# A change to a kernel

A Trainium2 kernel in raw Bass. Each change is traced through the code before it is run; then its result is given, and at the end why.

## The inputs

From the reference program:

~~~python
D_MODEL = 1024
BATCH = 1
SEQ = 512
DEPTH = 2
CHUNK = 64
N_MIXERS = 2
EPS = 1e-6
RET_HEADS = 4
RET_QK_DIM = D_MODEL // RET_HEADS
RET_V_DIM = 2 * D_MODEL // RET_HEADS
RET_QK_WIDTH = RET_HEADS * RET_QK_DIM
RET_WIDTH = RET_HEADS * RET_V_DIM
ROPE_BASE = 10000.0
ATT_HEADS = 16
ATT_HEAD_DIM = 2 * D_MODEL // ATT_HEADS
ATT_WIDTH = ATT_HEADS * ATT_HEAD_DIM
LEFT_CHUNKS = 8
BAND = (LEFT_CHUNKS + 1) * CHUNK
MAX_REL = 2 * CHUNK
N_RET_LAYERS = (DEPTH + 1) // 2
N_ATT_LAYERS = DEPTH // 2
DEPTH_2 = 1
D_MIX = 1024
GDN_HEADS = 4
GDN_HEAD_DIM = 128
GDN_WIDTH = 512
GDN_CONV = 4
GDN_CHUNK = 64
DSA_HEADS = 4
DSA_HEAD_DIM = 64
DSA_WIDTH = 256
DSA_Q_RANK = 256
DSA_KV_RANK = 128
IDX_HEADS = 4
IDX_DIM = 64
DSA_TOPK_MAX = 256
Q_BLOCK = 128
CONV_CH = 256
CONV_WIDTH = 31
MEM_LEN = 256
XA_HEADS = 4
XA_HEAD_DIM = 128
XA_WIDTH = 512
D_FF = 4 * D_MODEL
N_IN = 3 * GDN_WIDTH + GDN_WIDTH + 2 * GDN_HEADS + DSA_Q_RANK + DSA_KV_RANK + IDX_DIM + IDX_HEADS + 2 * CONV_CH
def setup_inputs(seed=0):
    out = dict(first_inputs(seed))
    for name, value in second_inputs(seed + 1).items():
        if name != "x":
            out[name + "_2"] = value
    return out
def setup_inputs(seed=0):
    import zlib
    import numpy as np
    out = dict(_drawn_inputs(seed))
    spreads = {}
    factors = {'att_q_g': 6.611,
     'att_k_g': 7.118,
     'norm_mix_2': 3.734,
     'gdn_norm_2': 8.0,
     'dsa_q_norm_2': 8.0,
     'dsa_k_norm_2': 8.0,
     'conv_dw_b_2': 6.028,
     'conv_ln_g_2': 28.724,
     'conv_ln_b_2': 22.474,
     'norm_mem_2': 8.0,
     'norm_cross_2': 8.0,
     'xa_q_norm_2': 8.0,
     'xa_k_norm_2': 8.0,
     'norm_mlp_2': 12.751}
    for name, (base, spread) in spreads.items():
        noise = np.random.default_rng([zlib.crc32(name.encode()), seed]).standard_normal(out[name].shape)
        drawn = base * np.exp(spread * noise) if base else spread * noise
        out[name] = __import__('jax').numpy.asarray(drawn.astype(out[name].dtype))
    for name, factor in factors.items():
        out[name] = (out[name] * factor).astype(out[name].dtype)
    return out
~~~

## The kernel

This version passes the check below. Parts that the changes do not touch are left out, as marked.

~~~python
from contextlib import ExitStack
import numpy as np
import concourse.bass as bass
from concourse import mybir
ALU = mybir.AluOpType
ACT = mybir.ActivationFunctionType
AX = mybir.AxisListType
F32 = mybir.dt.float32
F32R = mybir.dt.float32r
I32 = mybir.dt.int32
P = 128
D = 1024
S = 512
KT = D // P
NT = S // P
# ... lines 16 to 19 left out
AH, AD = 16, 128
# ... lines 21 to 42 left out
UNITS = [
    ("ret", RH * 12), ("ret_out", 16), ("att", AH // 2 * 8), ("att_out", 16),
# ... lines 45 to 64 left out
class Steps:
# ... lines 66 to 68 left out
    def done(self, name=None):
        self.count += 1
        if name is not None:
            self.marks[name] = (self.count, self.loop)
        return self.sem, 1
# ... lines 74 to 80 left out
    def at(self, name, i=None):
        value, loop = self.known.get(name, (1, None))
        if loop is None:
            return self.sem, value
        per, start, first = self.known["loop " + loop]
        return self.sem, (i - first) * per + value
    def last(self):
        if self.loop is None:
            return self.sem, self.count
        per, start, first = self.known.get("loop " + self.loop, (0, 0, 0))
        return self.sem, (self.i - self.first) * per + self.count
    def after(self, name, turns):
        value, loop = self.known.get(name, (1, None))
        per, start, first = self.known.get("loop " + str(loop), (0, 0, 0))
        return self.sem, (turns - 1) * per + value
def build(nc, ins, out, known):
    ctx = ExitStack()
    with ctx:
        def sb(name, shape, dt=F32, where=ctx):
            return where.enter_context(nc.sbuf_tensor(name, shape, dt))
        def sem(name):
            return ctx.enter_context(nc.semaphore(name))
# ... lines 103 to 133 left out
        acc = [ctx.enter_context(nc.psum_tensor(f"acc{b}", [P, S], F32)) for b in range(2)]
        sc = [ctx.enter_context(nc.psum_tensor(f"sc{b}", [P, S], F32)) for b in range(2)]
        ob = [ctx.enter_context(nc.psum_tensor(f"ob{b}", [P, S], F32)) for b in range(2)]
# ... lines 137 to 151 left out
        PE = Steps(sem("tensor_steps"), known.get("PE", {}))
        AC = Steps(sem("scalar_steps"), known.get("AC", {}))
        V = Steps(sem("vector_steps"), known.get("V", {}))
        G = Steps(sem("gpsimd_steps"), known.get("G", {}))
        VG = Steps(sem("gate_sums"), known.get("VG", {}))
        PA = Steps(sem("ada_products"), known.get("PA", {}))
# ... lines 158 to 160 left out
        def at(name, shape, offset, dt=F32):
            size = 4
            for n in shape[1:]:
                size *= n
            assert offset + size <= REGION, (name, offset + size)
            return nc.alloc_sbuf_tensor_at(name, shape, dt, offset=region + offset)
        KB = 1024
        Yh = at("Yh", [P, 16, S], 0, F32R)
        Yl = at("Yl", [P, 16, S], 32 * KB, F32R)
        W = 64 * KB
        ada_w0 = [at(f"ada_w0{n}", [P, KT, S], n * 16 * KB) for n in range(4)]
        ADA_PART = [(1, 0), (0, 0), (1, 4), (0, 4)]
        ada_g0 = at("ada_g0", [P, KT, D], 0)
        x_tok = at("x_tok", [P, NT, D], W)
        ada_accg = at("ada_accg", [P, D], W + 39 * KB)
        ada_acc1 = at("ada_acc1", [P, 3 * D], W)
        ada_w1 = at("ada_w1", [P, 2, 3 * D], W + 12 * KB)
        q_ = at("ret_q", [P, 2, S], W)
        k_ = at("ret_k", [P, 2, S], W + 4 * KB)
        v_ = at("ret_v", [P, NT, RV], W + 8 * KB)
        s_ = at("ret_gate", [P, 4, S], W + 16 * KB)
        t_ = at("ret_scores", [P, 10 * P], W + 24 * KB)
        tmp = at("ret_tmp", [P, 2, S], W + 29 * KB)
        dec = at("ret_decay", [P, S], W + 33 * KB)
        cos_ = at("cos", [P, S], W + 35 * KB)
        sin_ = at("sin", [P, S], W + 37 * KB)
        ang = at("ang", [P, S], W + 24 * KB)
        pos = at("pos", [P, S], W + 26 * KB, I32)
        o_ = [q_[:, 0, :], q_[:, 1, :], k_[:, 0, :], k_[:, 1, :]]
        aq = at("att_q", [P, 2, S], W)
        ak = at("att_k", [P, 2, S], W + 4 * KB)
# ... lines 192 to 198 stand in the diff
        ph = at("mix_first_high", [P, KT, S], W, F32R)
        pl = at("mix_first_low", [P, KT, S], W + 16 * KB, F32R)
        Mh = at("Mh", [P, KT, S], 0, F32R)
# ... lines 202 to 256 left out
        fsq = at("mlp_squares", [P, KT, S], W)
        fscale = at("mlp_scale", [P, S], W + 16 * KB)
# ... lines 259 to 284 left out
        KOFF = [0, 512, 896, 1152]
# ... lines 286 to 293 left out
        def product(e, bank, u, c, rhs_high, rhs_low, start=True, stop=True, k1=KT, inputs=None, late=None, hook=None):
            s = c % RING
            e.wait_ge(split_done, u + 1)
            for k in range(k1):
                if inputs is not None:
                    e.wait_ge(*V.at(f"{inputs}h{k}"))
                if late is not None and late[0] == k:
                    e.wait_ge(*late[1])
# ... lines 302 to 307 left out
                if hook is not None:
                    hook(k)
        def feat(e, bank, u, c, inputs=None):
# ... lines 311 to 331 left out
        def tok(e, u, c, tag, free, lh=hh, ll=hl, tiles=NT, between=None, banks=acc):
# ... lines 333 to 335 left out
            for t in range(tiles):
# ... lines 337 to 344 left out
                if t == tiles - 1:
# ... lines 346 to 404 left out
        def norm_vector(e, tag, g, bias=None, xin=None, normed=None, hhi=None, hlo=None, n=S):
            xin, normed, hhi, hlo = (xT, hn, hh, hl) if xin is None else (xin, normed, hhi, hlo)
            e.wait_ge(*PE.at(f"{tag}bc"))
            def rest(k):
                e.wait_ge(*AC.at(f"{tag}hi{k}"))
                x, high = normed[:, k, :], hhi[:, k, :].bitcast(F32)
                if bias is None:
                    e.tensor_tensor(hlo[:, k, :], x, high, ALU.subtract).then_inc(*V.done(f"{tag}h{k}"))
                else:
                    e.scalar_tensor_tensor(out=hlo[:, k, :], in0=x, scalar=bias(k), in1=high,
                                           op0=ALU.add, op1=ALU.subtract).then_inc(*V.done(f"{tag}h{k}"))
# ... lines 416 to 431 left out
        def out_squares(e, tag, turns, tiles, before=None):
            with e.Fori(0, turns) as i:
# ... lines 434 to 436 left out
                for b in range(tiles):
                    e.wait_ge(*V.at(f"{tag}x{b}", i))
                    e.activation(sq[:, b % 2, :].unsqueeze(1), xT[:, bass.ds(i * tiles + b, 1), :], ACT.Square)\
# ... lines 440 to 452 left out
        def flat_low(e, tag, j, g):
            e.wait_ge(*AC.at(f"{tag}hi{j}"))
            e.scalar_tensor_tensor(out=hl[:, j, :], in0=xT[:, j, :], scalar=sm(g, j, 1), in1=hh[:, j, :].bitcast(F32),
                                   op0=ALU.mult, op1=ALU.subtract).then_inc(*V.done(f"{tag}h{j}"))
        def out_tensor(e, tag, free, ready, gaps=None, between=None):
            c = U[tag]
            def turn(i):
                for half in range(2):
                    for b in range(2):
# ... lines 462 to 465 left out
                        product(e, ob[b], c + i * 4 + 2 * half + b, c + 2 * half + b,
                                lambda k: Yh[:, 8 * half + k, :], lambda k: Yl[:, 8 * half + k, :],
                                start=(half == 0), stop=(half == 1),
                                hook=None if between is None else lambda k: between(i, half, b, k))
# ... lines 470 to 498 left out
        def gate_sum(e, k):
            for half in range(2):
                c = slice(half * S, (half + 1) * S)
                x, o = ada_g0[:, k, c], sc[half][:, :] if k < KT - 1 else ada_accg[:, c]
                if k == 0:
                    step(e, e.tensor_scalar(o, x, cond[:, 0, 0:1], None, ALU.mult), VG)
                else:
                    step(e, e.scalar_tensor_tensor(out=o, in0=x, scalar=cond[:, 0, k:k + 1], in1=sc[half][:, :],
# ... lines 507 to 515 left out
        def _(e):
# ... lines 517 to 523 left out
            def load_ada0(n):
                part, k0 = ADA_PART[n]
                for j in range(KT // 2):
                    e.dma_start(ada_w0[n][:, 2 * j:2 * j + 2, :],
                                rows(ins["ada_w"][0], 2 * j, 2 * j + 2, part * D + k0 * P, S)).then_inc(ada_in[n][j], 16)
# ... lines 529 to 534 left out
            def load_ret(i, js):
                for j in js:
                    part, width, tile = columns_of[j]
                    c = U["ret"] + j
                    load(c + i * 12, c, i, rows(w, 0, KT, first[part] + i * width + tile * P))
# ... lines 540 to 557 left out
            with e.Fori(0, AH // 2) as i:
                for j in range(8):
                    c = U["att"] + j
                    load(c + i * 8, c, i, rows(w1, 0, KT, (j // 2) * AH * AD + (i * 2 + j % 2) * AD))
# ... lines 562 to 591 left out
        def _(e):
            def split(s, turn, k1=KT):
# ... lines 594 to 600 left out
                for k0 in range(0, k1, KT // 2):
                    low = e.tensor_tensor(wl[:, s, k0:k0 + KT // 2, :], raw[:, s, k0:k0 + KT // 2, :],
                                          wh[:, s, k0:k0 + KT // 2, :].bitcast(F32), ALU.subtract)
# ... lines 604 to 618 left out
            def split_low(u, half):
                s, k0 = u % RING, half * KT // 2
                e.wait_ge(high_done, u + 1)
                low = e.tensor_tensor(wl[:, s, k0:k0 + KT // 2, :], raw[:, s, k0:k0 + KT // 2, :],
                                      wh[:, s, k0:k0 + KT // 2, :].bitcast(F32), ALU.subtract)
# ... lines 624 to 644 left out
            def first_inverse(t):
                e.tensor_tensor(gTT[:, t, :, :], every(ident), gM0[t // 2][:, t % 2, :, :], ALU.subtract)\
# ... lines 647 to 672 left out
        def _(e):
# ... lines 674 to 692 left out
            def ada_rows(n):
                e.wait_ge(*PA.at(f"rows{n}"))
                e.wait_ge(*(PA.at(f"cols{n - 2}") if n >= 2 else AC.at(f"n0ss{NT - 1}")))
                e.activation(sq[:, n % 2, :], sc[n % 2][:, :], ACT.Copy).then_inc(*AC.done(f"rows{n}"))
# ... lines 697 to 711 left out
            with e.Fori(0, RH) as i:
# ... lines 713 to 732 left out
                for n in range(4):
# ... lines 734 to 736 left out
                    e.activation((dg if n == 0 else sc[n % 2])[:, :], ob[n % 2][:, :], ACT.Square)\
# ... lines 738 to 782 left out
                    e.wait_ge(*PE.at(f"{t}cols{j - 2}", i))
                e.activation(sq[:, j % 2, :], acc[j % 2][:, :], ACT.Square).then_inc(*AC.done(f"{t}sq{j}"))
                e.activation(dst, acc[j % 2][:, :], ACT.Copy,
                             scale=(qk_gain[:, 0:1] if j < 2 else 1.0)).then_inc(*AC.done(f"{t}qk{j}"))
# ... lines 787 to 794 stand in the diff
                    x = aS[:, h, QOFF[n]:QOFF[n] + (n + 1) * P]
                    r = h * 4 + n
                    e.activation(x, x, ACT.Exp, bias=amax[:, 0, r:r + 1], accum_out=amax[:, 1, r:r + 1])\
                     .then_inc(*AC.done(f"{t}exp{h}{n}"))
# ... lines 799 to 801 left out
                 .then_inc(*AC.done(f"{t}yh{h}"))
            def att_value(i, t, b):
                c = U["att"] + i * 8
# ... lines 805 to 812 stand in the diff
            e.wait_ge(*V.at("n1t0"))
            e.wait_ge(*V.at("mask"))
            for h in range(2):
# ... lines 816 to 824 left out
            with e.Fori(1, AH // 2) as i:
                AC.enter("att_scalar", i, 1)
                att_evict(i, "a", 0)
                att_turned(i, "a", 0, (0, 1))
# ... lines 829 to 831 left out
                att_turned(i, "a", 0, (2, 3))
                att_evict(i, "a", 2)
                att_turned(i, "a", 1, (0, 1))
                att_high(i - 1, i, "a", 0)
                att_evict(i, "a", 3)
                att_turned(i, "a", 1, (2, 3))
# ... lines 838 to 844 left out
                AC.leave(AH // 2 - 1)
            att_turned(0, "z", 0, (0, 1))
            att_exp(0, "z", 1)
            att_turned(0, "z", 0, (2, 3))
            att_high(AH // 2 - 1, 0, "z", 0)
            att_turned(0, "z", 1, range(NT))
            att_high(AH // 2 - 1, 0, "z", 1)
            e.wait_ge(bias_in[0], 32 * (AH // 2 + 1))
            e.wait_ge(bias_in[1], 32 * (AH // 2))
# ... lines 854 to 921 left out
            def dsa_relu(n):
                w_ = (n // DH + 2) * P
                e.wait_ge(*PE.at(f"d_idx{n}"))
                x = (sc + ob)[n % 4][:, 0:w_]
# ... lines 926 to 1026 left out
            def dsa_probs(g, h, part):
                if g:
                    e.wait_ge(*PE.at("d_o0"))
                e.wait_ge(*PE.at(f"d_pt{g}{h}{part}"))
                a = 0
                for n in range(*TURNED[part]):
                    w_ = (NT - n) * P
                    e.activation(dP[:, h, KOFF[n]:KOFF[n] + w_], bc[:, a:a + w_], ACT.Copy)\
                     .then_inc(*AC.done(f"d_ptc{g}{h}{part}"))
# ... lines 1036 to 1039 left out
            for n in range(SLOTS + 2):
# ... lines 1041 to 1045 left out
                if 1 <= n <= SLOTS:
# ... lines 1047 to 1049 left out
                    e.activation(gX[:, (n - 1) % 2, :, :], heads(sc[(n - 1) % 2]), ACT.Copy)\
# ... lines 1051 to 1074 left out
            for t in range(NT):
                e.wait_ge(*PE.at(f"g_vn{t}"))
                e.activation(gvn[:, t % 2, :, :], heads(sc[t % 2]), ACT.Copy).then_inc(*AC.done(f"g_vnc{t}"))
# ... lines 1078 to 1128 left out
            def cross_exp(h):
                e.wait_ge(*V.at(f"x_nm{h}"))
                for t in range(NT):
                    r = 4 * h + t
                    e.activation(xS[:, h, t, :], sc[t // 2][:, (t % 2) * MEM:(t % 2 + 1) * MEM], ACT.Exp,
# ... lines 1134 to 1186 left out
        def _(e):
# ... lines 1188 to 1200 left out
            def ada_rows(n):
                if n >= 2:
                    e.wait_ge(*AC.at(f"rows{n - 2}"))
                for k in range(KT):
# ... lines 1205 to 1207 left out
                    last = e.matmul(sc[n % 2][32 * g:32 * g + 32, :], cond[:, 0, k:k + 1].to_broadcast([P, 32]),
                                    ada_w0[n][:, k, :], start=(k < 4), stop=(k >= 4))
                last.then_inc(*PA.done(f"rows{n}"))
            def ada_turned(n):
                part, k0 = ADA_PART[n]
                c = part * KT + k0
# ... lines 1214 to 1249 left out
            def ret_head(i):
# ... lines 1251 to 1259 left out
                for n in range(NT):
                    if n >= 2:
                        e.wait_ge(*V.at(f"r_s{n - 2}", i))
                    for d in range(2):
                        last = e.matmul(sc[n % 2][:, 0:(NT - n) * P], k_[:, d, n * P:(n + 1) * P],
# ... lines 1265 to 1270 left out
                for n in range(4):
                    if n >= 2:
                        e.wait_ge(*AC.at(f"r_oc{n - 2}", i))
                    for t in range(NT):
                        last = e.matmul(ob[n % 2][:, t * P:S], v_[:, t, n * P:(n + 1) * P],
                                        t_[:, KOFF[t]:KOFF[t] + (NT - t) * P], start=(t == 0), stop=(t == NT - 1))
# ... lines 1277 to 1300 left out
            for n in range(0, KT, 2):
                for half in range(2):
                    for b in range(2):
# ... lines 1304 to 1312 left out
                        product(e, acc[b], u, u, lambda k: Yh[:, 8 * half + k, :], lambda k: Yl[:, 8 * half + k, :],
                                start=(half == 0), stop=(half == 1), hook=ada1_columns if last_unit else None)
# ... lines 1315 to 1319 left out
            for n in range(16, 24):
                last = e.matmul(sc[0][:, n:n + 1], ada_acc1[:, n * P:(n + 1) * P], ones[:, 0:1], start=True, stop=True)
            last.then_inc(*PE.done("ada1gate"))
            norm_spread(e, "n1")
            def att_scores(i, t, h, n):
# ... lines 1325 to 1331 left out
                e.matmul(sc[n % 2][:, 0:(n + 1) * P], aq[:, h, n * P:(n + 1) * P], ak[:, h, 0:(n + 1) * P],
                         start=True, stop=True).then_inc(*PE.done(f"{t}sc{h}{n}"))
            def att_turned(i, t, h, n):
                r = h * NT + n
# ... lines 1336 to 1344 stand in the diff
                last.then_inc(*PE.done(f"{t}pt{h}{n}"))
# ... lines 1346 to 1354 stand in the diff
                if n >= 2:
                    e.wait_ge(*V.at(f"{t}sum{n - 2}", i))
                turned_squares(e, sq[:, n % 2, :], (st, bc)[n % 2], f"{t}cols{n}")
            def att_qk(i, t, free, inputs=None):
# ... lines 1359 to 1367 left out
                for j in range(4):
# ... lines 1369 to 1372 left out
                    if t == "a":
                        if j == 0:
                            att_scores(i, t, 1, 2)
                            att_scores(i, t, 1, 3)
                            att_turned(i, t, 0, 0)
                            att_turned(i, t, 0, 1)
                        if j == 1:
                            att_turned(i, t, 0, 2)
                            att_turned(i, t, 0, 3)
                        if j == 2:
                            att_values(i, t, 0)
                            att_turned(i, t, 1, 0)
                            att_turned(i, t, 1, 1)
                        if j == 3:
                            att_turned(i, t, 1, 2)
                            att_turned(i, t, 1, 3)
            def att_vg(i, t):
# ... lines 1390 to 1392 left out
                def values_and_spread():
                    if t == "a":
                        att_values(i, t, 1)
                    e.wait_ge(*V.at(f"{t}root", i))
                    spread(e, f"{t}bc0", c0=8)
                tok(e, c + 4, U["att"] + 4, f"{t}v", [AC.at(f"{t}qk2", i), AC.at(f"{t}qk3", i)],
                    between={0: last_sums, 1: values_and_spread})
                e.wait_ge(*V.at(f"{t}k0", i))
# ... lines 1401 to 1411 stand in the diff
            att_qk(0, "p", lambda j: V.at(f"ret_outx{KT - 1}"), "n1")
            att_vg(0, "p")
            with e.Fori(1, AH // 2) as i:
# ... lines 1415 to 1417 left out
                PE.leave(AH // 2 - 1)
            def last_scores():
                att_scores(AH // 2, "z", 1, 2)
# ... lines 1421 to 1433 stand in the diff
                    for b in range(2):
                        if half == 0:
                            e.wait_ge(*(V.at(f"att_outx{n + b - 2}") if n else V.at(f"ag{b}", AH // 2 - 1)))
                        if n == 0 and b == 0:
                            e.wait_ge(*ready[half])
# ... lines 1439 to 1447 stand in the diff
                e.wait_ge(*AC.at(f"att_outsq{KT - 1}"))
                columns(e, sq[:, 1, :], 0, False, "last", f"nmcols{KT - 1}")
            def small_transposes():
# ... lines 1451 to 1493 left out
            def dsa_index(n):
# ... lines 1495 to 1502 left out
                e.matmul((sc + ob)[n % 4][:, 0:(t + 1) * P], dqi[r0:r0 + DD, h // 2, t * P:(t + 1) * P],
# ... lines 1504 to 1531 left out
            def gdn_grams(t):
# ... lines 1533 to 1538 left out
                for h in range(GH):
                    k = gqkv[:, 4 + h, t * P:(t + 1) * P]
                    last = e.matmul((sc + ob)[t][:, h * P:(h + 1) * P], k, k, start=True, stop=True)
                last.then_inc(*PE.done(f"g_kk{t}"))
            def gdn_products(t):
                e.wait_ge(*V.at(f"g_AT{t}"))
                e.wait_ge(*V.at("g_silu7"))
                for h in range(GH):
                    last = e.matmul((sc + ob)[t][:, h * P:(h + 1) * P], gqkv[:, 4 + h, t * P:(t + 1) * P],
# ... lines 1548 to 1563 left out
            for p in range(len(MIX)):
                u = U["mix"] + p
                if p == 0:
                    pair(e, u, u, "np", [V.at(f"att_outx{KT - 2 + b}") for b in range(2)], ph, pl,
# ... lines 1568 to 1570 left out
                if p >= 4:
# ... lines 1572 to 1576 left out
                    product(e, acc[p % 2], u, u, lambda k: hh[:, k, :], lambda k: hl[:, k, :],
                            hook=second_index if p == 11 else None)
# ... lines 1579 to 1624 left out
            def dsa_scores(g, h, part):
                r0 = h * DD
                i = g * 2 + h
                if part:
                    e.wait_ge(*V.at(f"d_s{i}{part - 1}"))
# ... lines 1630 to 1632 left out
                for n in range(*SCORES[part]):
# ... lines 1634 to 1636 left out
                last.then_inc(*PE.done(f"d_sc{i}{part}"))
            def dsa_transposes(g, h, part):
                e.wait_ge(*V.at(f"d_norm{g}{h}"))
                if part or h:
                    e.wait_ge(*AC.at(f"d_ptc{g}{h}{part - 1}" if part else f"d_ptc{g}02"))
# ... lines 1642 to 1644 left out
                for n in range(*TURNED[part]):
# ... lines 1646 to 1648 left out
                last.then_inc(*PE.done(f"d_pt{g}{h}{part}"))
            def dsa_values(g):
                e.wait_ge(*AC.at(f"d_ptc{g}12"))
                for n in range(NT):
                    for h in range(2):
                        last = e.matmul(bc[h * DD:(h + 1) * DD, n * P:S], dv[:, n, :],
                                        dP[:, h, KOFF[n]:KOFF[n] + (NT - n) * P], start=(n == 0), stop=(n == NT - 1))
# ... lines 1656 to 1662 left out
            def inverse_left(n):
# ... lines 1664 to 1666 left out
                for h in range(GH):
                    last = e.matmul(sc[n % 2][:, h * P:(h + 1) * P], gMT[:, n % 2, h, :], gT[:, n % 2, h, :],
# ... lines 1669 to 1696 left out
            def scan_values(t):
# ... lines 1698 to 1702 left out
                for h in range(GH):
                    last = e.matmul(sc[t % 2][:, h * P:(h + 1) * P], gTT[:, t, h, :], gvtok[:, t, h, :],
# ... lines 1705 to 1707 left out
            def scan_correction(t):
                e.wait_ge(*V.at(f"g_S{t - 1}"))
                e.wait_ge(*AC.at(f"g_wc{t}"))
                for h in range(GH):
                    last = e.matmul(sc[t % 2][:, h * P:(h + 1) * P], gwT[:, t, h, :], gst[(t - 1) % 2][:, h, :],
# ... lines 1713 to 1801 left out
            for t in range(NT):
# ... lines 1803 to 1805 left out
                spread(e, f"g_obc{t}", c0=4 * t, bank=sc[t % 2])
# ... lines 1807 to 1815 left out
            def out_flat(name, ready, k1, between=None, late=None):
                e.wait_ge(*ready)
                for j in range(KT):
                    if name == "mix_out" and j < 3:
                        mix_out_part(j, range(4))
                    else:
# ... lines 1822 to 1824 left out
                        product(e, bank, U[name] + j, U[name] + j, lambda k: Mh[:, k, :], lambda k: Ml[:, k, :], k1=k1,
                                late=late if j == 0 else None)
# ... lines 1827 to 1855 left out
            for h in range(XH):
                spread(e, f"x_bc{h}", 2, c0=16 + 2 * h, bank=(bc, ob[0], ob[1], sc[1])[h])
# ... lines 1858 to 1861 left out
            def cross_scores(h):
                if h == 0:
                    e.wait_ge(*V.at(f"x_kn{XH - 1}"))
                for n in range(2):
                    if h:
                        e.wait_ge(*AC.at(f"x_exp{h - 1}{2 * n + 1}"))
                    for t in range(2 * n, 2 * n + 2):
                        last = e.matmul(sc[n][:, (t % 2) * MEM:(t % 2 + 1) * MEM], xq[:, h, t * P:(t + 1) * P],
# ... lines 1870 to 1913 left out
            out_flat("xa_out", V.at("x_lo2"), 4, late=(3, V.at("x_lo3")))
# ... lines 1915 to 1944 left out
        def _(e):
# ... lines 1946 to 1968 left out
            for part in TURN_PARTS:
                step(e, e.scalar_tensor_tensor(out=ang[:, :], in0=tmp[:, 0, :], scalar=-part, in1=ang[:, :],
# ... lines 1971 to 1979 left out
            def ada_mod(n):
                part, k0 = ADA_PART[n]
                c = part * KT + k0
                e.wait_ge(*PA.at(f"cols{n}"))
                m = mod[:, 0, part, k0:k0 + 4]
                step(e, e.tensor_tensor(m, mod_bank[n][:, c:c + 4], sm("ada_b0", c, 4), ALU.add), V, f"mod0{n}")
                if part == 1:
# ... lines 1987 to 1991 left out
            def low(k):
                e.wait_ge(*AC.at(f"n0hi{k}"))
                e.scalar_tensor_tensor(out=hl[:, k, :], in0=hn[:, k, :], scalar=mod[:, 0, 0, k:k + 1],
                                       in1=hh[:, k, :].bitcast(F32), op0=ALU.add, op1=ALU.subtract)\
# ... lines 1996 to 2014 left out
            with e.Fori(0, RH) as i:
                V.enter("ret_vector", i)
                c = U["ret"] + i * 12
                for a, x in ((0, q_), (2, k_)):
# ... lines 2019 to 2025 left out
                    e.tensor_tensor(x1, x1, t2, ALU.subtract).then_inc(*V.done(f"r_rope{a}"))
                    step(e, e.tensor_tensor(x2, x2, t1, ALU.add), V, f"r_rope{a + 1}")
                e.wait_ge(decay_in, i * 16 + 16)
                for n in range(NT):
                    e.wait_ge(*PE.at(f"r_sc{n}", i))
                    e.tensor_tensor(t_[:, KOFF[n]:KOFF[n] + (NT - n) * P], sc[n % 2][:, 0:(NT - n) * P],
# ... lines 2032 to 2038 left out
                for n in range(1, 4):
                    e.wait_ge(*AC.at(f"r_sq{n}", i))
                    step(e, e.tensor_tensor(dg[:, :], dg[:, :], sc[n % 2][:, :], ALU.add), V, f"r_ss{n}")
# ... lines 2042 to 2048 left out
                def rest(n):
                    e.wait_ge(*AC.at(f"r_yh{n}", i))
                    e.tensor_tensor(Yl[:, bass.ds(i * 4 + n, 1), :], o_[n].unsqueeze(1),
                                    Yh[:, bass.ds(i * 4 + n, 1), :].bitcast(F32), ALU.subtract)\
# ... lines 2053 to 2107 left out
            step(e, e.tensor_tensor(mod[:, 1, 2, :], sc[0][:, 16:24], sm("ada_b1", 16, 8), ALU.add), V, "mod1gate")
            for h in range(2):
                e.memset(ab[0:CHUNK, h, S - CHUNK:S], NEG).then_inc(*V.done("mask"))
            def att_scores(i, t, h, n):
                x = aS[:, h, QOFF[n]:QOFF[n] + (n + 1) * P]
                r = h * 4 + n
                e.wait_ge(*PE.at(f"{t}sc{h}{n}", i))
                step(e, e.scalar_tensor_tensor(out=x, in0=sc[r % 2][:, 0:(n + 1) * P], scalar=rs[:, 0, r:r + 1],
# ... lines 2116 to 2129 left out
            def att_out_value(i, t, h):
                e.wait_ge(*PE.at(f"{t}o{h}", i))
                e.scalar_tensor_tensor(out=ay[:, h, :], in0=sc[h][:, :], scalar=0.5, in1=ag[:, h, :],
                                       op0=ALU.mult, op1=ALU.mult).then_inc(*V.done(f"{t}y{h}"))
            def att_low(pair, i, t, h):
                e.wait_ge(*AC.at(f"{t}yh{h}", i))
# ... lines 2136 to 2145 stand in the diff
                e.tensor_reduce(rs[:, 1, 4 * n:4 * n + 4], (st, bc)[n % 2][:, :].rearrange("p (t n) -> p t n", t=NT),
                                AX.X, ALU.add).then_inc(*V.done(f"{t}sum{n}"))
            def att_roots(i, t):
                e.wait_ge(*V.last())
                step(e, e.tensor_scalar(rs[:, 1, 0:16], rs[:, 1, 0:16], 1.0 / AD, EPS, ALU.mult, ALU.add), V)
                roots(e, 0, 16, f"{t}root")
                step(e, e.tensor_scalar(rs[:, 0, 0:8], rs[:, 0, 0:8], AD ** -0.5, None, ALU.mult), V)
# ... lines 2153 to 2157 left out
                e.scalar_tensor_tensor(out=ag[:, h, :], in0=ag[:, h, :], scalar=1.0, in1=acc[h][:, :],
                                       op0=ALU.add, op1=ALU.mult).then_inc(*V.done(f"{t}g{h}"))
            def att_second(i, t):
# ... lines 2161 to 2166 stand in the diff
                att_normalize(i, t, 0)
                att_gate(i, t, 1)
                e.wait_ge(bias_in[1], i * 32 + 32)
# ... lines 2170 to 2174 left out
            att_key(0, "p", 0)
            att_second(0, "p")
            with e.Fori(1, AH // 2) as i:
# ... lines 2178 to 2187 stand in the diff
                att_key(i, "a", 0)
                att_low(i - 1, i, "a", 1)
# ... lines 2190 to 2198 stand in the diff
                                       op0=ALU.mult, op1=ALU.add).then_inc(*V.done(f"att_outx{n}"))
            def att_out_sum(n):
                e.wait_ge(*AC.at(f"att_outsq{n}"))
# ... lines 2202 to 2206 left out
            def first_low(n):
                e.wait_ge(*AC.at(f"nphi{n}"))
                e.scalar_tensor_tensor(out=pl[:, n, :], in0=xT[:, n, :], scalar=sm("norm_mix", n, 1),
                                       in1=ph[:, n, :].bitcast(F32), op0=ALU.mult, op1=ALU.subtract).then_inc(*V.done(f"nph{n}"))
# ... lines 2211 to 2221 left out
            def mix_low(k):
                e.wait_ge(*AC.at(f"nmhi{k}"))
                e.tensor_tensor(hl[:, k, :], hn[:, k, :], hh[:, k, :].bitcast(F32), ALU.subtract).then_inc(*V.done(f"nmh{k}"))
# ... lines 2225 to 2246 left out
            def conv_input(j):
                e.wait_ge(*AC.at(f"mx{2 * j + 1}"))
                e.scalar_tensor_tensor(out=sc[j][:, :], in0=cg[:, j, :], scalar=1.0, in1=cy[:, j, :],
                                       op0=ALU.add, op1=ALU.mult).then_inc(*V.done(f"c_in{j}"))
            cw = SMALL["conv_dw"][0]
            def conv_tap(j, k):
                w_ = small[:, cw + j * CONVW + CONVW - 1 - k:cw + j * CONVW + CONVW - k]
                if k == 0:
                    e.wait_ge(*V.at(f"c_in{j}"))
                    e.tensor_scalar(co[:, j, :], sc[j][:, :], w_, None, ALU.mult).then_inc(*V.done(f"c_{k}{j}"))
                else:
                    e.wait_ge(*V.at(f"c_{k - 1}{j}"))
                    e.scalar_tensor_tensor(out=co[:, j, k:], in0=sc[j][:, 0:S - k], scalar=w_, in1=co[:, j, k:],
# ... lines 2260 to 2288 left out
            def index_sums(t):
                w_ = (t + 1) * P
                x = score[:, WOFF[t]:WOFF[t] + w_]
                for h in range(DH):
# ... lines 2293 to 2295 left out
                    if h == 0:
                        step(e, e.tensor_scalar(x, (sc + ob)[n % 4][:, 0:w_], wcol, None, ALU.mult), V, f"d_sum{n}")
                    else:
                        step(e, e.scalar_tensor_tensor(out=x, in0=(sc + ob)[n % 4][:, 0:w_], scalar=wcol, in1=x,
# ... lines 2300 to 2303 left out
            def keep_round(r):
# ... lines 2305 to 2309 left out
                for t in range(1, NT):
                    keys = slice(WOFF[t], WOFF[t] + (t + 1) * P)
# ... lines 2312 to 2314 left out
            def keep_mask(t):
                keys = slice(WOFF[t], WOFF[t] + (t + 1) * P)
# ... lines 2317 to 2323 left out
            def gdn_differences(t):
                e.wait_ge(*PE.at(f"g_D{t}"))
                e.wait_ge(*AC.at(f"g_eD{t}"))
                for h in range(GH):
                    r = 4 * t + h
                    e.scalar_tensor_tensor(out=gG[:, t, h, :], in0=ob[t % 2][:, h * P:(h + 1) * P],
                                           scalar=gc[:, 6, r:r + 1], in1=negsT[:, :], op0=ALU.subtract, op1=ALU.add)\
# ... lines 2331 to 2339 left out
            def centre():
                e.wait_ge(*PE.at("c_mbc"))
                for j in range(2):
                    e.tensor_tensor(co[:, j, :], co[:, j, :], bc[:, :], ALU.subtract).then_inc(*V.done(f"c_centered{j}"))
# ... lines 2344 to 2353 left out
            def conv_low():
                for j in range(2):
                    e.wait_ge(*AC.at(f"c_hi{j}"))
                    e.scalar_tensor_tensor(out=Ml[:, 6 + j, :], in0=co[:, j, :], scalar=0.5,
                                           in1=Mh[:, 6 + j, :].bitcast(F32), op0=ALU.mult, op1=ALU.subtract)\
# ... lines 2359 to 2383 left out
            step(e, e.tensor_tensor(gc[:, 8, :], bc[:, 16:32], gc[:, 6, :], ALU.subtract), V, "g_dld")
# ... lines 2385 to 2409 left out
            for t in range(NT):
                gdn_rows(t, "g_kk", sc + ob, gAT, "g_AT")
# ... lines 2412 to 2428 left out
            for t in (2, 3, 0, 1):
                gdn_rows(t, "g_kq", sc + ob, gQKT, "g_QKT")
            def dsa_scores(g, h, part):
                i = g * 2 + h
                e.wait_ge(*PE.at(f"d_sc{i}{part}"))
                if g:
                    e.wait_ge(*PE.at(f"d_pt0{h}{(1, 2, 2)[part]}"))
                a = 0
                for n in range(*SCORES[part]):
# ... lines 2438 to 2441 left out
                    e.scalar_tensor_tensor(out=x, in0=st[:, a:a + w_], scalar=dsc[:, col:col + 1], in1=m,
                                           op0=ALU.mult, op1=ALU.add).then_inc(*V.done(f"d_s{i}{part}"))
                    a += w_
                e.wait_ge(*V.last())
                for n in range(*SCORES[part]):
# ... lines 2447 to 2449 left out
                if part == 2:
# ... lines 2451 to 2461 left out
            def dsa_low(g):
                e.wait_ge(*AC.at(f"d_hi{g}"))
                e.tensor_tensor(Ml[:, 4 + g, :], bc[:, :], Mh[:, 4 + g, :].bitcast(F32), ALU.subtract)\
                 .then_inc(*V.done(f"d_lo{g}"))
            for n in range(SLOTS + 2):
                if n >= 2:
# ... lines 2468 to 2470 left out
                    e.tensor_tensor(x, x, half_columns(acc[m % 2][:, :], m, 1), ALU.subtract)\
# ... lines 2472 to 2517 left out
            def scaled(t):
                e.wait_ge(*PE.at(f"g_obc{t}"))
                e.scalar_tensor_tensor(out=goz[:, t, :, :], in0=goz[:, t, :, :], scalar=gc[:, 14, 0:1],
                                       in1=bank(sc[t % 2]), op0=ALU.mult, op1=ALU.mult).then_inc(*V.done(f"g_y{t}"))
            def low(t):
                e.wait_ge(*AC.at(f"g_hi{t}"))
                e.tensor_tensor(Ml[:, 0:GH, t * P:(t + 1) * P], goz[:, t, :, :],
                                Mh[:, 0:GH, t * P:(t + 1) * P].bitcast(F32), ALU.subtract).then_inc(*V.done(f"g_lo{t}"))
# ... lines 2526 to 2556 left out
            def memory_low(n):
                e.wait_ge(*AC.at(f"nkhi{n}"))
                k = slice(4 * n, 4 * n + 4)
                e.tensor_tensor(ml[:, k, :], mT[:, k, :], mh[:, k, :].bitcast(F32), ALU.subtract).then_inc(*V.done(f"nkh{n}"))
# ... lines 2561 to 2579 left out
            for h in range(XH):
                e.wait_ge(*PE.at(f"x_bc{h}"))
                e.tensor_tensor(xk[:, h, :], xk[:, h, :], (bc, ob[0], ob[1], sc[1])[h][:, 0:MEM], ALU.mult)\
# ... lines 2583 to 2595 left out
            def cross_maxima(h):
                for n in range(2):
                    r = 4 * h + 2 * n
                    e.wait_ge(*PE.at(f"x_sc{h}{n}"))
                    e.tensor_reduce(amax[:, 2, r:r + 2], sc[n][:, :].rearrange("p (t m) -> p t m", t=2), AX.X, ALU.max)\
# ... lines 2601 to 2739 left out
~~~

## The check

Each version is built for the chip and then run in the instruction-level simulator with its race detector on. The run must end, and the outputs must be finite and agree with the reference within bounds. A version can fail by a data race, a semaphore race, a deadlock, NaN or inf, wrong values, a read of memory that it has not written, or a refusal by the build. The simulator fills memory that was never written with NaN and refuses most reads of bytes that still belong to an earlier tile.

## Change 1, to the kernel above

~~~diff
--- before.py
+++ after.py
@@ -192,7 +192,11 @@
         av = at("att_v", [P, NT, 2 * AD], W + 8 * KB)
         ag = at("att_gate", [P, 2, S], W + 12 * KB)
         aS = at("att_scores", [P, 2, 10 * P], W + 16 * KB)
-        aP = at("att_probs_t", [P, 2, 10 * P], W + 26 * KB)
+        avh = at("att_v_high", [P, NT - 1, 2 * AD], W + 8 * KB, F32R)
+        avl = Yl[:, 14:16, :].rearrange("p h (t n) -> p h t n", t=NT)
+        aP = at("att_probs_t", [P, 10 * P], W + 26 * KB)
+        aPh = at("att_probs_high", [P, 9 * P], W + 26 * KB, F32R)
+        aPl = at("att_probs_low", [P, 9 * P], W + 31 * KB, F32R)
         ab = at("att_bias", [P, 2, S], W + 36 * KB)
         ay = at("att_y", [P, 2, S], W + 40 * KB)
         amax = sb("amax", [P, 3, 16])
@@ -787,8 +791,8 @@
             def att_turned(i, t, h, ns):
                 for n in ns:
                     e.wait_ge(*PE.at(f"{t}pt{h}{n}", i))
-                    e.activation(aP[:, h, KOFF[n]:KOFF[n] + (NT - n) * P], ob[n % 2][:, 0:(NT - n) * P],
-                                 ACT.Copy).then_inc(*AC.done(f"{t}pt{h}{n}"))
+                    e.activation((aP if n == NT - 1 else aPh)[:, KOFF[n]:KOFF[n] + (NT - n) * P],
+                                 ob[n % 2][:, 0:(NT - n) * P], ACT.Copy).then_inc(*AC.done(f"{t}pt{h}{n}"))
             def att_exp(i, t, h):
                 e.wait_ge(*V.at(f"{t}nm{h}", i))
                 for n in range(NT):
@@ -805,8 +809,12 @@
                 e.wait_ge(*(PE.at(f"{t}v", i) if b == 0 else (unit_used, c + 6)))
                 if t == "a" and b == 0:
                     e.wait_ge(*PE.at("ao1", i))
-                e.activation(av[:, 2 * b:2 * b + 2, :], acc[b][:, :].rearrange("p (t n) -> p t n", t=2),
-                             ACT.Copy).then_inc(*AC.done(f"{t}v{b}"))
+                if b == 0:
+                    e.activation(avh[:, 0:2, :], acc[0][:, :].rearrange("p (t n) -> p t n", t=2),
+                                 ACT.Copy).then_inc(*AC.done(f"{t}v0"))
+                else:
+                    e.activation(avh[:, 2, :], acc[1][:, 0:256], ACT.Copy).then_inc(*AC.done(f"{t}v2"))
+                    e.activation(av[:, 3, :], acc[1][:, 256:512], ACT.Copy).then_inc(*AC.done(f"{t}v1"))
             def att_gate(i, t, h):
                 e.wait_ge(unit_used, U["att"] + i * 8 + 7 + h)
                 e.activation(ag[:, h, :], acc[h][:, :], ACT.Tanh, scale=0.5).then_inc(*AC.done(f"{t}th{h}"))
@@ -1336,9 +1344,9 @@
                 if n == 0:
                     e.wait_ge(*(V.at(f"{t}norm1", i) if h else V.at("anorm0", i - 1)))
                 if r >= 2:
-                    e.wait_ge(*AC.at(f"{t}pt{(r - 2) // NT}{(r - 2) % NT}", i))
+                    e.wait_ge(*(AC.at(f"{t}pt03", i) if r == 5 else V.at(f"{t}pl{(r - 2) // NT}{(r - 2) % NT}", i)))
                 else:
-                    e.wait_ge(*AC.at(f"apt1{n + 2}", i - 1))
+                    e.wait_ge(*(AC.at("apt13", i - 1) if n else V.at("apl12", i - 1)))
                 for m in range(n, NT):
                     last = e.transpose(ob[n % 2][:, (m - n) * P:(m - n + 1) * P],
                                        aS[:, h, QOFF[m] + n * P:QOFF[m] + (n + 1) * P], ident)
@@ -1346,9 +1354,14 @@
             def att_values(i, t, h):
                 e.wait_ge(*V.at(f"{t}s1{h + 2}", i))
                 e.wait_ge(*AC.at(f"{t}pt{h}3", i))
-                for n in range(NT):
-                    last = e.matmul(sc[h][:, n * P:S], av[:, n, h * P:(h + 1) * P],
-                                    aP[:, h, KOFF[n]:KOFF[n] + (NT - n) * P], start=(n == 0), stop=(n == NT - 1))
+                e.wait_ge(*V.at(f"{t}pl{h}2", i))
+                for n in range(NT - 1):
+                    o, part = sc[h][:, n * P:S], slice(KOFF[n], KOFF[n] + (NT - n) * P)
+                    e.matmul(o, avh[:, n, h * P:(h + 1) * P], aPh[:, part], start=(n == 0), stop=False)
+                    e.matmul(o, avh[:, n, h * P:(h + 1) * P], aPl[:, part], start=False, stop=False)
+                    e.matmul(o, avl[:, h, n, :], aPh[:, part], start=False, stop=False)
+                last = e.matmul(sc[h][:, (NT - 1) * P:S], av[:, NT - 1, h * P:(h + 1) * P],
+                                aP[:, KOFF[NT - 1]:KOFF[NT - 1] + P], start=False, stop=True)
                 last.then_inc(*PE.done(f"{t}o{h}"))
             def att_squares(i, t, n):
                 e.wait_ge(*AC.at(f"{t}sq{n}", i))
@@ -1401,11 +1414,12 @@
                 spread(e, f"{t}bc1", c0=12)
                 att_scores(i, t, 0, 0)
                 att_scores(i, t, 0, 1)
-                e.wait_ge(*AC.at(f"{t}v0", i))
+                e.wait_ge(*V.at(f"{t}vl0", i))
                 feat(e, acc[0], c + 6, U["att"] + 6)
                 att_scores(i, t, 0, 2)
                 att_scores(i, t, 0, 3)
                 e.wait_ge(*AC.at(f"{t}v1", i))
+                e.wait_ge(*V.at(f"{t}vl1", i))
                 feat(e, acc[1], c + 7, U["att"] + 7)
                 att_scores(i, t, 1, 0)
                 att_scores(i, t, 1, 1)
@@ -1421,13 +1435,20 @@
                 att_scores(AH // 2, "z", 1, 3)
                 att_turned(AH // 2, "z", 0, 0)
                 att_turned(AH // 2, "z", 0, 1)
-            def last_values():
-                att_turned(AH // 2, "z", 0, 2)
-                att_turned(AH // 2, "z", 0, 3)
-                att_values(AH // 2, "z", 0)
-                for n in range(NT):
-                    att_turned(AH // 2, "z", 1, n)
-                att_values(AH // 2, "z", 1)
+            def last_turned(k):
+                if k == 1:
+                    att_turned(AH // 2, "z", 0, 2)
+                    att_turned(AH // 2, "z", 0, 3)
+                if k == 4:
+                    att_values(AH // 2, "z", 0)
+                    att_turned(AH // 2, "z", 1, 0)
+                    att_turned(AH // 2, "z", 1, 1)
+                if k == 7:
+                    att_turned(AH // 2, "z", 1, 2)
+                    att_turned(AH // 2, "z", 1, 3)
+            def last_values(k):
+                if k == 1:
+                    att_values(AH // 2, "z", 1)
             ready = [V.at("ayl1", AH // 4), V.at("ayl1", AH // 4 + 2)]
             for n in range(0, KT, 2):
                 for half in range(2):
@@ -1439,9 +1460,10 @@
                         u = U["att_out"] + 2 * n + 2 * half + b
                         product(e, acc[b], u, u, lambda k: Yh[:, 8 * half + k, :], lambda k: Yl[:, 8 * half + k, :],
                                 start=(half == 0), stop=(half == 1),
-                                late=(6, V.at("zyl1")) if n == 0 and half == 1 and b == 0 else None)
-                        if n == 0 and half == 0:
-                            (last_scores, last_values)[b]()
+                                late=(6, V.at("zyl1")) if n == 0 and half == 1 and b == 0 else None,
+                                hook={(0, 1): last_turned, (1, 0): last_values}.get((half, b)) if n == 0 else None)
+                        if n == 0 and half == 0 and b == 0:
+                            last_scores()
             def mix_squares():
                 e.wait_ge(*V.at(f"att_outss{KT - 2}"))
                 columns(e, dg, 0, "first", False)
@@ -2136,10 +2158,24 @@
                 e.tensor_tensor(Yl[:, bass.ds(pair * 2 + h, 1), :], ay[:, h, :].unsqueeze(1),
                                 Yh[:, bass.ds(pair * 2 + h, 1), :].bitcast(F32), ALU.subtract)\
                  .then_inc(*V.done(f"{t}yl{h}"))
+            def att_probs_low(i, t, h, n):
+                part = slice(KOFF[n], KOFF[n] + (NT - n) * P)
+                e.wait_ge(*AC.at(f"{t}pt{h}{n}", i))
+                e.tensor_tensor(aPl[:, part], ob[n % 2][:, 0:(NT - n) * P], aPh[:, part].bitcast(F32), ALU.subtract)\
+                 .then_inc(*V.done(f"{t}pl{h}{n}"))
+            def att_value_low(i, t, b):
+                tiles = slice(2 * b, 2 + b)
+                e.wait_ge(*AC.at(f"{t}v{2 * b}", i))
+                e.tensor_tensor(avl[:, :, tiles, :].rearrange("p h t n -> p t h n"),
+                                acc[b][:, 0:(512, 256)[b]].rearrange("p (t h n) -> p t h n", h=2, n=AD),
+                                avh[:, tiles, :].bitcast(F32).rearrange("p t (h n) -> p t h n", h=2), ALU.subtract)\
+                 .then_inc(*V.done(f"{t}vl{b}"))
             def att_first(i, t):
                 for n in (2, 3):
                     att_scores(i, t, 1, n)
                 att_maxima(t, 1)
+                att_probs_low(i, t, 0, 0)
+                att_probs_low(i, t, 0, 1)
                 att_normalize(i, t, 1)
             def att_sum(i, t, n):
                 e.wait_ge(*PE.at(f"{t}cols{n}", i))
@@ -2161,6 +2197,8 @@
                 att_key(i, t, 1)
                 e.wait_ge(bias_in[0], i * 32 + 32)
                 for n in range(NT):
+                    if n % 2 == 0:
+                        att_value_low(i, t, n // 2)
                     att_scores(i, t, 0, n)
                 att_maxima(t, 0)
                 att_gate(i, t, 0)
@@ -2178,10 +2216,14 @@
                 V.enter("att_vector", i, 1)
                 att_first(i, "a")
                 att_sum(i, "a", 0)
+                att_probs_low(i, "a", 0, 2)
                 att_sum(i, "a", 1)
                 att_out_value(i, "a", 0)
+                att_probs_low(i, "a", 1, 0)
+                att_probs_low(i, "a", 1, 1)
+                att_low(i - 1, i, "a", 0)
                 att_sum(i, "a", 2)
-                att_low(i - 1, i, "a", 0)
+                att_probs_low(i, "a", 1, 2)
                 att_sum(i, "a", 3)
                 att_roots(i, "a")
                 att_out_value(i, "a", 1)
@@ -2190,9 +2232,14 @@
                 att_second(i, "a")
                 V.leave(AH // 2 - 1)
             att_first(0, "z")
-            for h in range(2):
-                att_out_value(0, "z", h)
-                att_low(AH // 2 - 1, 0, "z", h)
+            att_probs_low(0, "z", 0, 2)
+            att_out_value(0, "z", 0)
+            att_probs_low(0, "z", 1, 0)
+            att_probs_low(0, "z", 1, 1)
+            att_low(AH // 2 - 1, 0, "z", 0)
+            att_probs_low(0, "z", 1, 2)
+            att_out_value(0, "z", 1)
+            att_low(AH // 2 - 1, 0, "z", 1)
             def att_out_add(n):
                 e.wait_ge(unit_used, U["att_out"] + n // 2 * 4 + n % 2 + 3)
                 e.scalar_tensor_tensor(out=xT[:, n, :], in0=acc[n % 2][:, :], scalar=mod[:, 1, 2, n:n + 1], in1=xT[:, n, :],
~~~

### Trace

1. Hunks in order.
- Declarations: `avh` [P,3,256] F32R at W+8 KB; `avl` is a view of `Yl[:, 14:16, :]`; `aP` loses its head axis; `aPh` at W+26 KB, `aPl` at W+31 KB.
- Scalar `att_turned`: copies ob into `aPh` for n = 0..2 and into `aP` for n = 3.
- Scalar `att_value`: b = 1 becomes two copies, marks `v2` then `v1`.
- Tensor `att_turned`: waits on ob move to `V pl..`, with AC kept for n = 3.
- Tensor `att_values`: three F32R products for n = 0..2, one F32 product for n = 3.
- Tensor `att_vg`: waits on `vl0`, `vl1`.
- Tail: `last_turned` and `last_values` become hooks inside products.
- Vector: new `att_probs_low`, `att_value_low`, and their places in first, second, loop and tail.

2. Space and layout. `avh` covers W+8..11 KB; `av[:, 3, :]` is W+11..12 KB, disjoint. `aPh` has 1152 floats, W+26..30.5 KB. `aP[1152:1280]` is W+30.5..31 KB. `aPl` is W+31..35.5 KB, and `ab` starts at W+36 KB. KOFF = [0,512,896,1152], so n = 2 ends at 896+256 = 1152, exactly the size of `aPh` and `aPl`. No overlap arises.

3. Operands. `aPh`, `aPl`, `avh`, `avl` are all F32R and written under F32R names; vector reads use `.bitcast(F32)`. `aP` and `av` for n = 3 are F32 on both sides. Each new `tensor_tensor` has one PSUM input (ob or acc) and one SBUF input, which respects the limit of one PSUM tensor input that the Trainium skill states on its PSUM page. The value view for b = 0 is [P,2,2,128] on all three operands; for b = 1 it is [P,1,2,128], from `acc[1][:, 0:256]` and `slice(2, 3)`. Shapes agree.

4. Does one-head `aPh` get overwritten while head 0 is still read? Scalar writes head 1, n = 0 after `PE pt10`. On PE, j = 2 runs `att_values(i, t, 0)` and then `att_turned(i, t, 1, 0)`; matmuls complete in program order, so pt10 follows o0. Vector's read for pl02 precedes it too, because `att_values` waits `pl{h}2`. The next turn's head 0 follows `att_values(i, t, 1)` on PE. The same chain covers `aPl`, whose writer waits for pt. Closed.

5. ob reuse, r = h*4+n: r = 2 waits pl00, r = 3 pl01, r = 4 pl02, r = 5 AC pt03, r = 6 pl10, r = 7 pl11. The next turn's r = 0 waits apl12 and r = 1 waits apt13. Only n = 3 has no low part, so each wait names the last reader of its bank. On the first z call, `V.at("apl12", 7)` is the last trip. With the vector read waiting for the scalar copy, the two never read one ob bank together.

6. `avl` lives in heads 14 and 15 of `Yl`. Earlier those rows serve the preceding output product, which finishes before the n1 norm feeding attention. Loop `att_low` writes pairs 0..6, heads 0..13. The tail writes pair 7: row 14 after `att_out_value(0,"z",0)` waits zo0, row 15 after zo1. `avl[:, h]` is read by `att_values` of that same h only, so neither row goes early. In a middle trip, i = 4, `att_value_low` waits `av0`; scalar's av0 waited `PE ao1`, the last reader of the old values. Rows 14 and 15 are multiplied as Y only at k = 6, 7, behind `late=(6, V.at("zyl1"))`. Closed.

7. Can the loop lock? Vector: scores 12, 13, maxima 1, pl00, pl01, normalize 1, sum0, pl02, sum1, y0, pl10, pl11, low0, sum2, pl12, sum3. Scalar needs nm1, which precedes pl00. PE's turned 02 needs pl00, available once scalar copied pt00. `att_values` 0 needs pl02, turned 12 needs pl10; neither vector step waits on a later PE step. low0 waits yh0; scalar's `att_high` sits after turned 1 (0,1) and needs only y0. sum2 needs cols2, whose vector gate is sum0. The exact places of `att_squares` are in left-out lines; the printed gates show no cycle.

8. Value part. PE issues scores 00, 01, then waits vl0; vector's vl0 needs only v0 and stands before s00. PE runs unit c+6, issues scores 02, 03, then waits v1 and vl1; vector's vl1 follows s01 and needs v2. Scalar's b = 1 waits `unit_used` c+6, so units through c+5 are done. No ring. Acc[0] is overwritten after vl0, acc[1] after v1 and vl1.

9. Tail. half 0, b = 0, then scores 12, 13, turned 00, 01. b = 1: k = 1 turned 02, 03; k = 4 values 0, turned 10, 11; k = 7 turned 12, 13. half 1, b = 0: k = 1 values 1, before k = 6 waits zyl1. Scalar: turned 0 (0,1), exp 1, turned 0 (2,3), high 0, turned 1, high 1. Vector: pl02, y0, pl10, pl11, low0, pl12, y1, low1. high 0 needs y0, y0 needs zo0, which needs pl02 and pt03: both earlier. zo1 needs pl12 and pt13: both reachable. Hooks write sc and ob while the product group is open in acc, so no `first_mm` crosses banks.

10. Accumulation: n = 0 starts over all 512 columns; every later product has start=False; the last, on columns 384..511, has stop=True. The first product names the whole bank, so bits are set everywhere. The dropped low-by-low term is tiny.

11. Remaining suspicion: `v2` fires after the copy of `acc[1][:, 0:256]`, and the following copy of `acc[1][:, 256:512]` is still allowed to run while vector reads acc[1] for vl1. No line orders those two reads. The Trainium skill's PSUM page counts ScalarE and VectorE reads of one bank and quadrant as a collision if simultaneous. On time, vector reaches vl1 only after s00 and s01, which need PE's spread and scores issued after the value units, while scalar's two 256-column copies can start at the end of those units. Overlap is therefore unlikely, and no bytes are written by either. It stays a possible fault, not a certain one.

12. Weighing. Space, dtypes, bank reuse, the borrowed `Yl` rows and the waits all close. The riskiest new access is `avl` in rows 14 and 15, closed by `att_out_value` waiting `PE.at(f"{t}o{h}")` before `att_low`. The acc[1] read pair is the one item left open, and only as a narrow timing window. The forecast is a pass, with a bank conflict as the main alternative.

Verdict before the run: it passes the check (chance of passing: 73 in 100).

### Result

The version failed with a data race.

~~~text
PsumBankConflict: PSUM bank conflict (core 0): DVE READ(acc1) and the earlier Activation READ(acc1) both use PSUM bank 1, partitions 0-31, and nothing orders them: the earlier instruction is Activation instruction #171 and engine DVE is only synchronized with Activation instructions through #170.
Prior Instruction I-1803 : ACT Activation out=[dt.float32@att_v_79_set+768:[[1024, 128], [1, 256]]] in=[dt.float32@acc1_set+256:[[512, 128], [1, 256]], 0, 1, 0] func=ActivationFunctionType.Copy  update:S[scalar_steps]++1
Current Instruction I-9821 : DVE TensorTensor wait:S[scalar_steps]>=277 out=[dt.float32r@Yl_56_set+7424:[[8192, 128], [512, 2], [1, 128]]] in=[dt.float32@acc1_set:[[512, 128], [1, 256]], dt.float32@att_v_high_82_set+512:[[768, 128], [1, 256]]] op=AluOpType.subtract  update:S[vector_steps]++1
~~~

## Trying a fix

Step 11 found this fault: Activation #171 is the `v1` copy from acc1+256, while the DVE subtract waits only for `scalar_steps` 277, the `v2` mark. `att_value_low` must wait for `v1` when b = 1; that later scalar mark also covers `v2`.

~~~diff
--- before.py
+++ after.py
@@ -2166,5 +2166,5 @@
             def att_value_low(i, t, b):
                 tiles = slice(2 * b, 2 + b)
-                e.wait_ge(*AC.at(f"{t}v{2 * b}", i))
+                e.wait_ge(*AC.at(f"{t}v{b}", i))
                 e.tensor_tensor(avl[:, :, tiles, :].rearrange("p h t n -> p t h n"),
                                 acc[b][:, 0:(512, 256)[b]].rearrange("p (t h n) -> p t h n", h=2, n=AD),
~~~

For b = 0 the wait is unchanged. For b = 1 it now follows both copies out of `acc[1]`, and the second copy has no wait of its own, so no new ring of waits arises. No count, mark or space changes. The remaining risk is a second fault behind the first, in the tail hooks or the borrowed `Yl` rows; the printed waits close both, so a pass is likely. Chance of passing: 85 in 100.

The patched version passed the check.

The run confirms that waiting on `v1` orders the reported pair, and that no second fault hid behind it in this check; the patched version was not run on a chip. The patch cures the fault and keeps the whole change. It gives up only the overlap of the `vl1` subtract with the second ScalarE copy. Issuing the `v1` copy before the `v2` copy, each with its own mark, would also put both before the old wait.

## Why change 1 failed

Two engines may not access one PSUM bank in the same 32 partitions at once. The Trainium skill's PSUM page includes reads against reads and disjoint columns: ScalarE-read with VectorE-read was measured as `PSUM_COLLISION`, mostly with wrong data. How often these two would overlap on a chip was not run. Before the change, one ScalarE copy emptied each value bank and VectorE did not read the values there.

The trace in hindsight. Step 11 named the right pair and then dismissed it: "Overlap is therefore unlikely, and no bytes are written by either." It took a likely schedule for an order and gave two reads less weight than a write. The PSUM page that it cited includes reads against reads, and the check fails a conflicting pair that no wait orders, whatever the timing.

The place of `vl1` after s01 does not cover the second copy: no printed wait ties the scores to it. Step 12 repeated the error by leaving the pair open "only as a narrow timing window" and forecasting a pass. Step 8 checked `vl1` for a ring and for the reuse of `acc[1]` by PE, but not against the second scalar reader.

The space sums of step 2, the `ob` waits of step 5 and the `Yl` rows of step 6 hold, and the patched version passed with them unchanged.

To carry over. When one PSUM evacuation is split into two instructions on one engine and another engine gains a read of that bank in the same 32 partitions, check that waits order it against each of the two, even if all only read and the columns are disjoint. Where it follows both, its wait must cover the last of them. An expected delay does not replace the wait.
